# A change to a kernel

A Trainium2 kernel in raw Bass. Each change is traced through the code before it is run; then its result is given, and at the end why.

## The inputs

From the reference program:

~~~python
D_MODEL = 1024
BATCH = 1
SEQ = 512
DEPTH = 2
GRID_W = 64
CTX_LEN = 256
N_MIXERS = 2
N_ATTN_LAYERS = (DEPTH + N_MIXERS - 1) // N_MIXERS
N_RET_LAYERS = DEPTH // N_MIXERS
HEAD_DIM = 64
N_HEADS = D_MODEL // HEAD_DIM
N_KV_HEADS = N_HEADS // 4
GQA_GROUP = N_HEADS // N_KV_HEADS
WINDOW = 128
ATTN_BLOCK = 128
ATTN_PROJ = (N_HEADS + 2 * N_KV_HEADS) * HEAD_DIM
RET_HEADS = D_MODEL // 256
RET_QK_DIM = D_MODEL // RET_HEADS
RET_V_DIM = 2 * D_MODEL // RET_HEADS
RET_VWIDTH = 2 * D_MODEL
RET_CHUNK = 128
RET_PROJ = 2 * D_MODEL + 2 * RET_VWIDTH
D_FF = -(-8 * D_MODEL // (3 * 256)) * 256
ROPE_BASE = 10000.0
EPS = 1e-6
NEG_INF = -1e30
N_GROUPS = 4
GROUP_W = D_MODEL // N_GROUPS
HEADS = 4
HEAD_DIM_2 = GROUP_W // HEADS
CHUNK = 128
DIFF_QK = HEAD_DIM_2 // 2
ROT_HALF = DIFF_QK // 2
ROPE_THETA = 10000.0
Q_BLOCK = 128
D_FF_2 = 2816
G_AU, G_AV, G_BX, G_BB, G_BC, G_CF, G_DQ, G_DK, G_DV = range(9)
IN_COLS = 9 * GROUP_W
KV_COL0 = G_DK * GROUP_W
def setup_inputs(seed=0):
    out = dict(first_inputs(seed))
    for name, value in second_inputs(seed + 1).items():
        if name != "x":
            out[name + "_2"] = value
    return out
def setup_inputs(seed=0):
    import zlib
    import numpy as np
    out = dict(_drawn_inputs(seed))
    spreads = {}
    factors = {'norm1_g': 6.986,
     'norm2_g': 5.839,
     'attn_q_norm': 8.0,
     'attn_k_norm': 8.0,
     'attn_sink': 8.0,
     'ret_gn_g': 8.0,
     'norm1_g_2': 5.331,
     'norm2_g_2': 26.606,
     'gmlp_bs_2': 64.0,
     'lambda_q1_2': 41.89,
     'lambda_k1_2': 5.937,
     'lambda_q2_2': 119.643,
     'lambda_k2_2': 8.0,
     'subln_g_2': 200.0,
     'final_g_2': 23.787,
     'gmlp_ws_2': 2.704}
    for name, (base, spread) in spreads.items():
        noise = np.random.default_rng([zlib.crc32(name.encode()), seed]).standard_normal(out[name].shape)
        drawn = base * np.exp(spread * noise) if base else spread * noise
        out[name] = jnp.asarray(drawn.astype(out[name].dtype))
    for name, factor in factors.items():
        out[name] = (out[name] * factor).astype(out[name].dtype)
    return out
~~~

## The kernel

This version passes the check below. Parts that the changes do not touch are left out, as marked.

~~~python
from contextlib import ExitStack
import concourse.bass as bass
from concourse import mybir
import numpy as np
ALU = mybir.AluOpType
ACT = mybir.ActivationFunctionType
F32 = mybir.dt.float32
F32R = mybir.dt.float32r
BF16 = mybir.dt.bfloat16
AX = mybir.AxisListType.X
P = 128
D = 1024
KT = D // P
S = 512
# ... lines 15 to 19 left out
LAST = [len(c) - 1 for c in CHUNKS]
HALVED = (0, 2)
TAIL_AT = 4
WIDE_DOWN = (0, 4, 4, 3)
EARLY = [(3, v) for v in range(16)]
MORE = ((), (2, 5), (2, 5))
H = 512
RING = 6
Q = 384
NV = 6 * D // P
NA = 6 * D // 512
A0 = 4
EPS = 1e-6
UNIT = KT * P
ALL = ((0, S, 0), (S, T, 1))
IMG = ((0, S, 0),)
U0 = -(S + P)
# ... lines 37 to 43 stand in the diff
        self.handles, self.n = {}, {}
    def handle(self, name):
        if name not in self.handles:
            self.handles[name] = self.ctx.enter_context(self.nc.semaphore(name))
            self.n[name] = 0
        return self.handles[name]
    def up(self, name, event, by=1):
        h = self.handle(name)
        self.n[name] += by
        self.values[name, event] = self.n[name]
        return h, by
# ... lines 55 to 60 stand in the diff
    return (3 if ch == 0 else 0) if l in HALVED else CHUNKS[l][ch]
def halves_order(l, ch):
    js = range(plain(l, ch), CHUNKS[l][ch])
    out = []
    for j in js:
        if j == js[0]:
            out += [(j, 1), (j, 2), (j, 6), (j, 7), (j, 5)]
        elif j < js[-1]:
            out += [(j, 1), (j - 1, 3), (j - 1, 4), (j, 6), (j, 7), (j, 2), (j, 5)]
        else:
            out += [(j, 1), (j - 1, 3), (j - 1, 4), (j, 6), (j, 7), (j, 5), (j, 2), (j, 4), (j, 3)]
    return out
def side(l, j, nj):
    return (nj - 1 - j) % 2 if l in HALVED else 0
def plan_units():
    units, first = [], {}
# ... lines 77 to 97 left out
        self.keys, self.place, self.before, self.pairs = [], {}, {}, []
# ... lines 99 to 144 left out
        self.before[key] = max(held)[1] if held else None
# ... lines 146 to 160 left out
class Memory:
    def __init__(self, nc, ctx, W):
# ... lines 163 to 165 left out
        self.X = t("X", [P, KT, T])
# ... lines 167 to 177 left out
        self.CAC = t("CAC", [P, 2, KT, 32])
        self.CIN = t("CIN", [P, 2, KT, 2])
# ... lines 180 to 182 left out
        self.ONE = t("ONE", [P, P])
        self.EPSC = t("EPSC", [P, 1])
        self.LG = t("LG", [P, 8])
        self.CW = t("CW", [P, 2, FT, 3])
        self.FG = t("FG", [P, KT])
        self.PS = [ctx.enter_context(nc.psum_tensor(f"PS{b}", [P, 1024], F32)) for b in range(4)]
        self.LT = [self.MOD[:, 3, 4 * i:4 * i + 4, :].rearrange("p a b -> p (a b)") for i in range(4)]
# ... lines 190 to 200 left out
    def tile(self, name, shape, dt=F32):
        n = 2 if dt == BF16 else 4
        for s in shape[1:]:
            n *= s
        out = self.nc.alloc_sbuf_tensor_at(name, shape, dt, offset=self.top)
# ... lines 206 to 221 left out
    def first_ada(self, stage):
        self.AR0 = []
        for i, at in enumerate(FIRST_ADA):
            self.top = stage + at
            self.AR0.append(self.tile(f"AR0{i}", [P, 4, 512]))
        self.top = stage + FIRST_ADA[1] + 4 * 2048
        self.EV0 = self.tile("EV0", [P, 512])
    def feed_forward(self):
        t, stage = self.tile, self.top
        self.WK = [t(f"WK{i}", [P, T]) for i in range(4)]
# ... lines 232 to 380 left out
def square_place(M, tag, k):
    return M.SQ4[k - 4] if tag == "1b" else M.WK[k % 2]
# ... lines 383 to 393 left out
    return M.NORM[tag in ("1a", "2a", "3a", "final")][:2]
# ... lines 395 to 398 left out
    return M.NORM[tag in ("1a", "2a", "3a", "final")][2][(KT * g + k) % 5][:, 0:b - a]
# ... lines 400 to 457 left out
                at["up", ch, j] = tiles
# ... lines 459 to 468 left out
def tensor_program(PE, M, on, FIRST):
    PS, HH, HL, WH, WL = M.PS, M.HH, M.HL, M.hi, M.lo
    def product(u, dst, src, nk, segs, after=None, ready=None, between=None):
# ... lines 472 to 474 left out
        hi, lo = src
# ... lines 476 to 509 left out
    def product_tail(u, src, nk, tag, after):
        hi, lo = src
# ... lines 512 to 522 left out
    def mean_part(tag, g, i):
        a, b, _ = groups(tag)[g]
        left = KT - alone(tag)
        PE.wait_ge(*(on("squared", (tag, alone(tag) + i - 1, g)) if i else on("square_summed", piece(tag, alone(tag) - 1, g))))
        t = square_place(M, tag, alone(tag) + i - 1)[:, a:b] if i else M.WK[2][:, a:b]
        mm = PE.matmul(mean_place(PS, tag)[:, a:b], M.ONE[:, :], t, start=(i == 0), stop=(i == left))
# ... lines 529 to 563 left out
                    mm.then_inc(*on.up("product", u + v))
    def product_rows(u, nk, k0, width, tiles, dst, first, last, ready=None, paired=False, event=None, between=None, done=True):
        PE.wait_ge(*on("w_lo", u))
        for at in range(nk * len(tiles)):
            if between:
                between(at)
            k, m = (at // len(tiles), tiles[at % len(tiles)]) if ready else (at % nk, tiles[at // nk])
            if ready and m == tiles[0]:
                PE.wait_ge(*on(ready[0], (*ready[1:], k0 + k)))
            for i, (h, w) in enumerate(((HH, WH), (HH, WL), (HL, WH))):
                mm = PE.matmul(dst(m), h[:, k0 + k, m * P:(m + 1) * P], w(u)[:, k * width:(k + 1) * width],
                               start=(first and k == 0 and i == 0 and not (paired and m % 2)),
                               stop=(last and k == nk - 1 and i == 2 and not (paired and m % 2 == 0)))
            if event and k == nk - 1 and event(m):
                mm.then_inc(*on.up(*event(m)))
        if done:
# ... lines 580 to 586 stand in the diff
                mm = PE.matmul(M.acc[32 * q:32 * q + 32, :], M.CAC[:, l // 2, 4 * half + q, :], buf[half][:, q, :],
                               start=(half == 0), stop=(half == 1))
            mm.then_inc(*on.up("ada_sum", (l, nb, half)))
    def ada_turn(l, nb, ev):
        PE.wait_ge(*on("ada_copied", (l, nb)))
        for s in range(4):
            c = FIRST_PARTS[nb] * 8 + 2 * s
            mm = PE.matmul(M.tr[:, c:c + 2], ev[:, s * P:(s + 1) * P], M.SEL[:, :],
                           start=True, stop=True)
        mm.then_inc(*on.up("ada_turned", (l, nb)))
    def before_part(l, nb):
        return (l, nb - 1) if nb else (l - 1, NA - 1) if l else None
    def first_mean_square():
# ... lines 600 to 609 stand in the diff
        if k == 2:
            ada_turn(0, 2, M.EV0)
            first_part(3)
        if k == 3:
            ada_turn(0, 3, M.EV0)
    def project(l, segs, between=None):
        u = FIRST["out", l]
        if l == 0:
            PE.wait_ge(*on("o_lo", (5, 1)))
        if l:
            product_pair(u, PS, segs, ("mix_lo", l), between)
        for n in range(2 * (l > 0), KT - 2):
            product(u + n, PS[n % 2], (HH, HL), KT, segs, ("x_out", (l, n - 2)) if n > 1 else None)
        product_tail(u + KT - 2, (HH, HL), KT, f"{l}b", [("x_out", (l, n)) for n in (KT - 4, KT - 3)])
    def halves(l, ch):
        up, nj, c0 = FIRST["up", l, ch], CHUNKS[l][ch], start(l, ch)
# ... lines 626 to 714 left out
    def context_mean(k):
        if k == 5:
            PE.wait_ge(*on("context_squared", 0))
            PE.matmul(mean_place(PS, "2a")[:, S:T], M.ONE[:, :], M.WK[2][:, S:T], start=True, stop=True).then_inc(
                *on.up("mean_square", ("2a", 0)))
    def attention():
        u = FIRST["qkv"]
        buf = (flat(M.aV, 0, 8).rearrange("p (a n) -> p a n", a=4), M.aAR)
# ... lines 723 to 728 left out
        def beside(p, at, squares_at, turn_at):
            if at == squares_at and p != 1:
                square_sum(p)
            if at == turn_at and p > 1:
                ada_turn(0, A0 + QK[p], M.aKF)
        product_pair(u, PS, ALL, ("h_lo", "0a", 0), beside_first)
        for p in range(2, 10):
# ... lines 736 to 740 left out
            ada_sum(0, A0 + QK[p], buf, (0, A0 + QK[p] - 1))
        for half in range(2):
# ... lines 743 to 746 left out
        for step in range(HEADS + LAG + 2):
# ... lines 748 to 871 left out
    def mixers(l):
# ... lines 873 to 946 left out
        for step in range(len(heads) + 3):
# ... lines 948 to 975 left out
            else:
                fourier(step - 6 * pace)
            j = step - 2
            if 0 <= j < len(heads):
                PE.wait_ge(*on("d_prob", (l, j)))
                PE.wait_ge(*(on("d_turned", (l, j - 1)) if j else on("dv_copied", (l, 1))))
                if j > 3 and j % 4 == 0:
                    PE.wait_ge(*on("d_out", (l, heads[j - 4][0])))
                for m in range(heads[j][2]):
                    mm = PE.transpose(PS[2][:, m * P:(m + 1) * P], M.dP[0][j % 3][:, m * P:(m + 1) * P], M.dID[:, :])
                mm.then_inc(*on.up("d_transposed", (l, j)))
        def square_sums(k):
            for t in range(2 if k == 2 else 0):
                PE.wait_ge(*on("o_squared", (l, t)))
                PE.wait_ge(*(on("mix_lo", (l, 5)) if t else on("d_out", (l, heads[-1][0]))))
                for a, b, _ in segs:
# ... lines 992 to 999 stand in the diff
    attention()
    project(0, ALL)
    feed_forward(0)
    retention()
    feed_forward(1)
    for l in (2, 3):
        project(l, segments(l), mixers(l))
        feed_forward(l)
    for i in range(2):
        mean_part("final", 1, i)
def scalar_program(AC, M, on, FIRST, W):
    PS, X, HH, MOD = M.PS, M.X, M.HH, M.MOD
    COPY, SQUARE, IDENT, EXP = ACT.Copy, ACT.Square, ACT.Identity, ACT.Exp
    def refill(place):
        for u in W.batch.get(place, ()):
            refill_one(u)
# ... lines 1016 to 1026 left out
    def ada_copy(l, nb, ev):
        AC.wait_ge(*on("ada_sum", (l, nb, 1)))
        if nb:
            AC.wait_ge(*on("ada_turned", (l, nb - 1)))
        AC.activation(ev, M.acc, COPY).then_inc(*on.up("ada_copied", (l, nb)))
    def rsqrt(tag, dst, var, tmp, ready):
        AC.wait_ge(*on(*ready))
        AC.activation(dst, var, ACT.Abs_reciprocal_sqrt, bias=M.EPSC[:, 0:1]).then_inc(*on.up("rsqrt", tag))
        AC.wait_ge(*on("rsqrt", tag))
        AC.activation(tmp, dst, SQUARE, scale=0.5 ** 0.5).then_inc(*on.up("rsqrt_half", tag))
    def square(tag, k, n):
        AC.activation(M.WK[k % 2][:, 0:n], X[:, k, 0:n], SQUARE).then_inc(*on.up("squared", (tag, k)))
# ... lines 1039 to 1043 left out
    def first_norm():
        for k in range(KT):
# ... lines 1046 to 1052 left out
            for a, b, j in ALL:
                i = AC.activation(t[:, a:b], t[:, a:b], IDENT, bias=MOD[:, 0, k, j:j + 1], scale=M.SCL[:, 0, 0, k, j:j + 1])
# ... lines 1055 to 1057 left out
    def tail_square(tag, k, g):
# ... lines 1059 to 1061 left out
        AC.activation(square_place(M, tag, k)[:, a:b], X[:, k, a:b], SQUARE).then_inc(*on.up("squared", (tag, k, g)))
# ... lines 1063 to 1140 left out
    def turned_high(l, n):
        AC.wait_ge(*on("t_raw", (l, n)))
        if n == 3:
            AC.wait_ge(*on("product", FIRST["up", l, 0] + 2 * plain(l, 0) - 1))
            dst, src = HH[:, 0:4, Q:T], M.TF[:, 4:8, 0:Q]
        else:
            dst, src = M.XH[:, n], M.X2[:, :, :] if n == 1 else M.XF[:, n]
        AC.activation(dst, src, COPY).then_inc(*on.up("t_hi", (l, n)))
    def halves(l, ch, ada):
        up, nj, c0 = FIRST["up", l, ch], CHUNKS[l][ch], start(l, ch)
# ... lines 1151 to 1154 left out
        def place(j):
            s = side(l, j, nj)
            return M.WK[2 * s], M.WK[2 * s + 1], half_banks(PS, s)
# ... lines 1158 to 1164 left out
        def silu(j, h):
            SG = place(j)[0][:, h * Q:h * Q + Q]
            AC.wait_ge(*on("joined", (l, c0 + j, 7 if h else 4)))
            AC.activation(SG, SG, ACT.Silu).then_inc(*on.up("gate_half", (l, c0 + j, h)))
# ... lines 1169 to 1172 left out
        def middle(j):
            AC.wait_ge(*on("joined", (l, c0 + j, 4)))
            AC.activation(PS[3][:, 0:T], place(j)[0][:, :], COPY, scale=M.CW[:, l - 2, c0 + j, 1:2]).then_inc(
                *on.up("conv_mid", (l, c0 + j)))
        def conv_silu(j):
            AC.wait_ge(*on("gate_taken_conv", (l, c0 + j)))
            AC.activation(place(j)[0][:, :], PS[3][:, 0:T], ACT.Silu).then_inc(*on.up("gate_silu", (l, c0 + j)))
# ... lines 1180 to 1182 left out
        for q, (_, _) in enumerate(order):
# ... lines 1184 to 1196 left out
            if ch == 0 and i == 1 and j == js[1]:
                AC.wait_ge(*on("cb_load", ada))
                AC.activation(M.CB[:, :, :], M.CB[:, :, :], ACT.Silu).then_inc(*on.up("cb", ada))
# ... lines 1200 to 1221 left out
    def feed_forward(l, ada, tag):
# ... lines 1223 to 1225 left out
        for ch, nj in enumerate(CHUNKS[l]):
            up, down, c0 = FIRST["up", l, ch], FIRST["down", l, ch], start(l, ch)
            for j in range(plain(l, ch)):
                jj, u, s = c0 + j, up + 2 * j, side(l, j, nj)
                SG, HF = M.WK[2 * s], M.WK[2 * s + 1]
# ... lines 1231 to 1237 left out
                if l < 2:
                    AC.activation(SG[:, 0:n], gate[:, 0:n], ACT.Silu).then_inc(*on.up("gate_taken", (l, jj)))
                else:
                    AC.activation(SG[:, 0:n], gate[:, 0:n], COPY, scale=M.CW[:, l - 2, jj, 1:2]).then_inc(*on.up("conv_mid", (l, jj)))
# ... lines 1242 to 1244 left out
                    AC.activation(SG[:, 0:n], SG[:, 0:n], ACT.Silu).then_inc(*on.up("gate_silu", (l, jj)))
                if jj == 0 and ada is not None and l not in HALVED:
                    AC.wait_ge(*on("cb_load", ada))
                    AC.activation(M.CB[:, :, :], M.CB[:, :, :], ACT.Silu).then_inc(*on.up("cb", ada))
# ... lines 1249 to 1257 left out
            if l in HALVED:
                halves(l, ch, ada)
# ... lines 1260 to 1270 left out
    def attention():
        u = FIRST["qkv"]
        def key_high(half):
            src = M.aQ[:, 6 + half, :]
            AC.wait_ge(*on("rope", 8 + half))
            AC.wait_ge(*on("rope_ctx", 8 + half))
            for g in range(2):
                own, other = slice(64 * g, 64 * g + 64), slice(64 - 64 * g, 128 - 64 * g)
                kg = M.aK[:, 2 * half + g, :, :]
                for i, (a, b) in enumerate(((0, L), (L, T))):
                    AC.activation(kg[own, 0, a:b], src[own, a:b], COPY).then_inc(*on.up("k_hi", (half, g, i)))
                    AC.activation(kg[other, 1, a:b], src[own, a:b], COPY).then_inc(*on.up("k_hi2", (half, g, i)))
        for p, n in enumerate(QK):
# ... lines 1284 to 1290 left out
            AC.activation(M.aSQ[:, :], PS[p % 2][:, 0:T], SQUARE).then_inc(*on.up("q_squared", n))
            refill(u + p + 2)
            if n < 8:
                ada_copy(0, A0 + n, M.aKF[:, 0:512])
# ... lines 1295 to 1298 left out
                AC.wait_ge(*on("k_hi2", (n - 6, 1, 1)))
            dst = M.aQ[:, n, S:T] if n < 8 else M.aQ[:, n - 2, 0:L]
            AC.activation(dst, raw[:, S:T], COPY).then_inc(*on.up("rope_ctx", n))
            if p in (3, 4):
                key_high(p - 3)
        def stack(b, g):
            own = slice(64 * g, 64 * g + 64)
            dst = M.aQS[b % 2][:].rearrange("p (t g) n -> p g t n", g=2)
            if b > 1:
                AC.wait_ge(*on("a_scores", 16 * b - 17))
            AC.activation(dst[own, g], M.aQ[own, :, b * P:(b + 1) * P], COPY).then_inc(*on.up("q_hi", (b, g)))
        AC.wait_ge(*on("rope", QK[-1]))
        for g in range(2):
            stack(0, g)
        for v in range(2):
            refill(u + 12 + v)
        for i in range(3):
# ... lines 1316 to 1321 stand in the diff
                w = len(keys(i // 16)) * P
                AC.wait_ge(*on("a_transposed", i))
                if i > 3:
                    AC.wait_ge(*on("a_values", (i - 4) // 2))
                AC.activation(M.aPT[i % 4][:, 0:w], PS[2][:, 0:w], COPY).then_inc(*on.up("a_turned", i))
            i = step
            if i < HEADS:
                b, n = i // 16, i % 16
                w = len(keys(b)) * P
                AC.wait_ge(*on("a_max", i))
                AC.wait_ge(*on("a_sink", i))
                AC.activation(M.aP[i % 4][:, 0:w + 1], M.aP[i % 4][:, 0:w + 1], EXP, bias=M.aNM[:, n:n + 1], scale=-1.0,
                              accum_out=M.aRSM[:, n:n + 1]).then_inc(*on.up("a_exp", i))
                if n in (4, 9) and b < 5:
                    stack(b + 1, n // 9)
            i = step - LAG - 3
# ... lines 1338 to 1343 left out
    def retention():
# ... lines 1345 to 1352 left out
        for h in range(4):
# ... lines 1354 to 1362 left out
            for e in range(2):
                refill(u + 6 + e)
                AC.wait_ge(*on("product", u + 4 + e))
                AC.activation(M.rG[:, e, :], bank(PS, 1 + 2 * e), ACT.Silu).then_inc(*on.up("r_gate", (h, e)))
            refill(u + 8)
            lf, lb = M.LG[:, h:h + 1], M.LG[:, h + 4:h + 5]
            AC.wait_ge(*on("r_dist", (h, 1)))
            AC.activation(M.rDC[:, :], M.rDC[:, :], EXP, scale=lf).then_inc(*on.up("r_decay_exp", (h, 0)))
            AC.activation(M.rTMP, M.rTMP, EXP, scale=lb).then_inc(*on.up("r_decay_exp", (h, 1)))
# ... lines 1372 to 1387 left out
            def gate(e):
                AC.wait_ge(*on("product", u + 8 + e))
                AC.activation(M.rG[:, e, :], bank(PS, 2 * e - 4), ACT.Silu).then_inc(*on.up("r_gate", (h, e)))
# ... lines 1391 to 1396 left out
            for e in range(4):
                AC.wait_ge(*on("r_values", (h, e)))
                AC.activation(M.rSQ[:, e, :], bank(PS, RS_BANKS[e]), SQUARE).then_inc(*on.up("r_squared", (h, e)))
# ... lines 1400 to 1426 left out
    def mixers(l):
# ... lines 1428 to 1438 left out
        for q, t in enumerate((T1, T2)):
            mm = nt // 2
            AC.activation(t[:, 0:mm * L], flat(M.AV, q * mm, (q + 1) * mm), SQUARE).then_inc(*on.up("av_squared", (l, q)))
# ... lines 1442 to 1447 left out
        for p in range(ROWS_AT):
# ... lines 1449 to 1451 left out
            if p == 5:
                AC.wait_ge(*on("lambda_dots", l))
                AC.activation(M.LAM[:, 0:2], M.LAM[:, 0:2], EXP).then_inc(*on.up("lambda_exp", l))
# ... lines 1455 to 1459 left out
        def middle(v):
            AC.wait_ge(*on("conv_product", (l, v)))
            AC.activation(T2[:, 0:n], T1[:, 0:n], COPY, scale=M.SW[:, v, 1:2]).then_inc(*on.up("sconv_mid", (l, v)))
# ... lines 1463 to 1491 left out
        for step in range(len(heads) + 3):
# ... lines 1493 to 1507 left out
            if j < len(heads):
                w = heads[j][2] * P
                for mp in range(2):
                    p = M.dP[mp][j % (3 - mp)][:, 0:w]
                    AC.wait_ge(*on("d_max", (l, j, mp)))
                    AC.activation(p, p, EXP, bias=M.dNM[:, j % 4, mp:mp + 1], scale=-1.0,
                                  accum_out=M.dRL[:, j % 4, mp:mp + 1]).then_inc(*on.up("d_exp", (l, j, mp)))
            if step < 6 * pace and step % pace == pace - 1:
                z_copy(ROWS_AT + step // pace)
            if step in (2 * pace + 1, 5 * pace + 1):
                middle(step // (3 * pace))
            if step >= 6 * pace:
                fourier(step - 6 * pace)
        N = [*M.dP[0], M.dP[1][0]]
        AC.wait_ge(*on("d_out", (l, heads[-1][0])))
        for t in range(2):
            AC.activation(N[t][:, 0:n], M.OD[:, t, 0:n], SQUARE).then_inc(*on.up("o_squared", (l, t)))
        for t in range(2):
            rsqrt(("o", l, t), N[2 + t][:, 0:n], PS[2 + t][:, 0:n], N[t][:, 0:n], ("o_square_sum", (l, t)))
# ... lines 1527 to 1543 stand in the diff
    refill(1)
    ada_copy(0, 1, M.EV0[:, :])
    first_norm()
    attention()
    project(0, "0b", T)
    norm("0b", 0, 1, lambda v, g: ("x_out", (0, KT - 2 + v, g)), FIRST["up", 0, 0])
    feed_forward(0, 1, "1a")
    norm("1a", 1, 0, lambda v, g: ("x_down", (0, LAST[0], KT - 2 + v, g)), FIRST["ret"])
    retention()
    norm("1b", 1, 1, lambda v, g: ("r_out", (3, 2 + v, g)), FIRST["up", 1, 0])
    feed_forward(1, 2, "2a")
    norm_image(FIRST["zin", 2])
    for l in (2, 3):
        n = segments(l)[-1][1]
        mixers(l)
        AC.wait_ge(*on("mix_lo", (l, 7)))
        project(l, f"{l}b", n)
# ... lines 1561 to 1565 left out
def vector_program(VE, M, on, FIRST, W):
    PS, X, HH, HL, MOD, SCL = M.PS, M.X, M.HH, M.HL, M.MOD, M.SCL
# ... lines 1568 to 1573 left out
    def step(ins, event):
        ins.then_inc(*on.up("step", event))
        VE.wait_ge(*on("step", event))
# ... lines 1577 to 1602 left out
    def ada_bias(l):
        VE.wait_ge(*on("ada_taken", ada_order(l - 1)[-1]))
        for j in range(2):
            n = NV if j in ada_columns(l, NV - 1) else 2 * KT
            i = VE.tensor_tensor(MOD[:, l, 0:n, j], MOD[:, l, 0:n, j], M.ADB[:, l, 0:n], ALU.add)
        step(i, ("mod", l, 0))
        scales(l, 0, 0, NV)
    def newton(tag, dst, var, tmp):
        VE.wait_ge(*on("rsqrt_half", tag))
        step(VE.scalar_tensor_tensor(tmp, var, EPS, tmp, ALU.add, ALU.mult), ("newton", tag))
        VE.scalar_tensor_tensor(dst, tmp, 1.5, dst, ALU.subtract, ALU.mult, reverse0=True).then_inc(*on.up("rms", tag))
        VE.wait_ge(*on("rms", tag))
    def first_norm():
        newton("0a", M.RI[:, 0:T], PS[2][:, 0:T], M.RS[:, 0:T])
        def scaled(k):
            if k > 4:
# ... lines 1619 to 1624 stand in the diff
                for j in range(2):
                    i = VE.tensor_tensor(MOD[:, 0, v:v + 4, j], tr[:, v:v + 4, j], M.ADB[:, 0, v:v + 4], ALU.add)
            step(i, ("mod", 0, ("first", k0)))
            for j in range(2):
                i = VE.scalar_tensor_tensor(SCL[:, 0, 0, k0:k0 + 4, j], MOD[:, 0, KT + k0:KT + k0 + 4, j], 1.0,
                                            M.GN[:, 0, 0, k0:k0 + 4], ALU.add, ALU.mult)
            step(i, ("scl", 0, ("first", k0)))
        def low(k):
            VE.wait_ge(*on("h_hi", ("0a", 0, k)))
            VE.tensor_tensor(HL[:, k, :], M.TT[k % 5][:, :], HH[:, k, :].bitcast(F32),
                             ALU.subtract).then_inc(*on.up("h_lo", ("0a", 0, k)))
        scaled(0)
        scaled(1)
        refill(0)
        refill(1)
        finish(0)
# ... lines 1641 to 1653 left out
    def scaled(tag, l, which, g, k):
# ... lines 1655 to 1659 left out
        VE.scalar_tensor_tensor(scaled_tile(M, tag, g, k), X[:, k, a:b], SCL[:, l, which, k, j:j + 1], RI[:, a:b],
# ... lines 1661 to 1729 left out
    def last_norm():
        def scale(g, tiles):
            a, b, _ = groups("final")[g]
            for k in tiles:
                VE.scalar_tensor_tensor(X[:, k, a:b], X[:, k, a:b], M.FG[:, k:k + 1], norm_tiles(M, "final")[0][:, a:b], ALU.mult,
                                        ALU.mult).then_inc(*on.up("final", (k, g)))
        update = down_tail(3, "final")
# ... lines 1737 to 1739 left out
        scale(0, range(4))
        update(0, 1)
        scale(0, range(4, KT))
        update(1, 1)
        root("final", 1)
        scale(1, range(KT))
    def down(l, ch, m, segs, src):
        VE.wait_ge(*on("product", FIRST["down", l, ch] + m))
        for a, b, j in segs:
            i = VE.scalar_tensor_tensor(X[:, m, a:b], src[:, a:b], MOD[:, l, 40 + m, j:j + 1], X[:, m, a:b], ALU.mult, ALU.add)
        i.then_inc(*on.up("x_down", (l, ch, m)))
    def down_tail(l, tag):
        def update(v, g):
# ... lines 1753 to 1755 left out
            VE.scalar_tensor_tensor(X[:, m, a:b], tail_place(PS, tag, v, g), MOD[:, l, 40 + m, j:j + 1], X[:, m, a:b],
                                    ALU.mult, ALU.add).then_inc(*on.up("x_down", (l, LAST[l], m, g)))
        return update
    def out_tail(l):
        def update(v, g):
# ... lines 1761 to 1763 left out
            VE.scalar_tensor_tensor(X[:, n, a:b], tail_place(PS, f"{l}b", v, g), MOD[:, l, 16 + n, j:j + 1], X[:, n, a:b],
                                    ALU.mult, ALU.add).then_inc(*on.up("x_out", (l, n, g)))
        return update
    def retention_tail(v, g):
        a, b, _ = groups("1b")[g]
        VE.wait_ge(*(on("product", FIRST["ret"] + 62 + v) if g else on("tail", ("1b", v))))
        for e in range(2):
            f = 4 + 2 * v + e
            i = VE.scalar_tensor_tensor(X[:, f, a:b], PS[v][:, 512 * g + L * e:512 * g + L * e + L], MOD[:, 1, 16 + f, 0:1],
                                        X[:, f, a:b], ALU.mult, ALU.add)
        i.then_inc(*on.up("r_out", (3, 2 + v, g)))
    def project(l, segs):
        u = FIRST["out", l]
        for n in range(KT - 2):
            VE.wait_ge(*on("product", u + n))
            for a, b, j in segs:
                i = VE.scalar_tensor_tensor(X[:, n, a:b], PS[n % 2][:, a:b], MOD[:, l, 16 + n, j:j + 1], X[:, n, a:b],
# ... lines 1781 to 1786 stand in the diff
        dst, a, b = ((M.XF[:, 0], M.TF[:, 0:4, Q:T], M.TF[:, 0:4, 0:Q]), (M.X2[:, :, :], M.TF[:, 4:8, Q:T], M.XF[:, 0]),
                     (M.XF[:, 2], M.TF[:, 4:8, Q:T], M.TF[:, 0:4, Q:T]),
                     (M.TF[:, 4:8, 0:Q], M.TF[:, 4:8, 0:Q], M.X2[:, :, :]))[n]
        if n in (1, 3):
            VE.wait_ge(*on("t_raw", (l, n // 2)))
        VE.tensor_tensor(dst, a, b, ALU.subtract).then_inc(*on.up("t_raw", (l, n)))
    def turned_low(l, n):
        VE.wait_ge(*on("t_hi", (l, n)))
        if n == 3:
            dst, src, hi = HL[:, 0:4, Q:T], M.TF[:, 4:8, 0:Q], HH[:, 0:4, Q:T]
        else:
            dst, src, hi = M.XL[:, n], M.X2[:, :, :] if n == 1 else M.XF[:, n], M.XH[:, n]
        VE.tensor_tensor(dst, src, hi.bitcast(F32), ALU.subtract).then_inc(*on.up("t_lo", (l, n)))
    def weight_sum(u, i):
        up, gate, SF, before = M.WR[u % 3], M.WR[(u + 1) % 3], M.SF, W.pair_before[u]
        if before is not None and i != 7:
# ... lines 1803 to 1814 left out
    def halves(l, ch, ada):
        up, nj, c0 = FIRST["up", l, ch], CHUNKS[l][ch], start(l, ch)
# ... lines 1817 to 1821 left out
        def place(j):
            s = side(l, j, nj)
            return M.WK[2 * s], M.WK[2 * s + 1], half_banks(PS, s)
# ... lines 1825 to 1865 left out
        for q in range(len(order)):
# ... lines 1867 to 1906 left out
            if i == 1 and ("up", ch, j) in slots:
                if ch == 0:
                    VE.wait_ge(*on("cb", ada))
                ada_tiles(l, slots["up", ch, j])
# ... lines 1911 to 1922 left out
    def feed_forward(l, ada):
        segs = segments(l)
        n = segs[-1][1]
        slots = ada_slots(l) if ada is not None else {}
        for ch, nj in enumerate(CHUNKS[l]):
            up, first, c0 = FIRST["up", l, ch], FIRST["down", l, ch], start(l, ch)
            for j in range(plain(l, ch)):
                jj, u, s = c0 + j, up + 2 * j, side(l, j, nj)
                SG, HF = M.WK[2 * s], M.WK[2 * s + 1]
# ... lines 1932 to 1946 left out
                if ada is not None and l not in HALVED:
                    if jj == 0:
                        VE.wait_ge(*on("cb", ada))
                    ada_tiles(l, slots["up", ch, j][:1])
# ... lines 1951 to 1972 left out
                if ada is not None and l not in HALVED:
                    ada_tiles(l, slots["up", ch, j][1:])
            if l in HALVED:
                halves(l, ch, ada)
            for m in range(KT if ch < LAST[l] else KT - 1 if l == 1 else KT - 2):
# ... lines 1978 to 1991 left out
                if ada is not None:
                    ada_tiles(l, slots.get(("down", ch, m), ()))
                if ada is not None and ch == LAST[l] and m == 0:
                    ada_bias(ada)
    def attention():
        u = FIRST["qkv"]
        VE.wait_ge(*on("table", "attention"))
        def key_low(half):
            src = M.aQ[:, 6 + half, :]
            for g in range(2):
                own, other = slice(64 * g, 64 * g + 64), slice(64 - 64 * g, 128 - 64 * g)
                kg = M.aK[:, 2 * half + g, :, :]
                for i, (a, b) in enumerate(((0, L), (L, T))):
                    hi = kg[own, 0, a:b].bitcast(F32)
                    VE.wait_ge(*on("k_hi", (half, g, i)))
                    VE.tensor_tensor(kg[own, 1, a:b], src[own, a:b], hi, ALU.subtract)
                    VE.tensor_tensor(kg[other, 0, a:b], src[own, a:b], hi, ALU.subtract).then_inc(*on.up("k_lo", (half, g, i)))
# ... lines 2009 to 2020 left out
            if n in (6, 7):
                VE.wait_ge(*on("k_hi2", (n - 6, 1, 1)))
                VE.wait_ge(*on("k_lo", (n - 6, 1, 1)))
            dst = M.aQ[:, n, 0:S] if n < 8 else M.aQ[:, n - 2, L:T]
            VE.tensor_tensor(dst, raw[:, 0:S], M.aT2[:, :], ALU.add).then_inc(*on.up("rope", n))
            if p in (3, 4):
                key_low(p - 3)
        def stack(b, g):
            own, other = slice(64 * g, 64 * g + 64), slice(64 - 64 * g, 128 - 64 * g)
            dst = M.aQS[b % 2][:].rearrange("p (t g) n -> p g t n", g=2)
            VE.wait_ge(*on("q_hi", (b, g)))
            VE.tensor_tensor(dst[other, g], M.aQ[own, :, b * P:(b + 1) * P], dst[own, g].bitcast(F32),
                             ALU.subtract).then_inc(*on.up("q_stacked", (b, g)))
        VE.wait_ge(*on("rope", QK[-1]))
        for g in range(2):
            stack(0, g)
        ada_finish(0, 2, 4 * A0, NV)
# ... lines 2038 to 2043 stand in the diff
        VE.wait_ge(*on("aSK", 0))
        for at in range(HEADS + LAG + 5):
            i = at
            if i < HEADS:
                b, n = i // 16, i % 16
                w = len(keys(b)) * P
                VE.wait_ge(*on("a_scores", i))
                m0 = P if b == 0 or b > 3 else 0
                if i > 3:
                    VE.wait_ge(*on("a_transposed", i - 4))
                VE.tensor_tensor_reduce(M.aP[i % 4][:, 0:w], PS[n % 2][:, 0:w], M.aMK[:, m0:m0 + w], -0.125,
                                        M.aSK[:, n:n + 1], ALU.add, ALU.min, M.aNM[:, n:n + 1]).then_inc(*on.up("a_max", i))
            i = at - 1
            if 0 <= i < HEADS:
                b, n = i // 16, i % 16
                w = len(keys(b)) * P
                VE.wait_ge(*on("a_exp", i))
# ... lines 2061 to 2073 left out
    def retention():
# ... lines 2075 to 2096 left out
        for h in range(4):
# ... lines 2098 to 2189 left out
            for n in range(4 if h < 3 else 2):
                half = n % 2
                VE.wait_ge(*on("product", o + n))
                for v in range(2):
                    f = 2 * n + v
                    i = VE.scalar_tensor_tensor(X[:, f, 0:S], PS[half][:, 512 * v:512 * v + 512], MOD[:, 1, 16 + f, 0:1],
                                                X[:, f, 0:S], ALU.mult, ALU.add)
                i.then_inc(*on.up("r_out", (h, n)))
                refill(o + 2 + n)
    def mixers(l):
# ... lines 2200 to 2225 left out
            VE.tensor_scalar(LAM[:, 2:3], LAM[:, 2:3], lam0, -1.0, ALU.add, ALU.mult).then_inc(*on.up("step", ("lambda", l, 2)))
            VE.tensor_scalar(M.SLG[:, :], M.SLG[:, :], 1.0 - lam0, None, ALU.mult).then_inc(*on.up("step", ("subln", l)))
# ... lines 2228 to 2281 left out
        def low(k, a, b, src, event):
            VE.wait_ge(*on("mix_hi", event))
            VE.tensor_tensor(HL[:, k, a:b], src, HH[:, k, a:b].bitcast(F32), ALU.subtract).then_inc(*on.up("mix_lo", event))
# ... lines 2285 to 2315 left out
                step(VE.reciprocal(sums, sums), ("d_sum", l, j))
                VE.tensor_tensor(sums[:, 1:2], sums[:, 1:2], LAM[:, 2:3], ALU.mult)
                step(VE.tensor_scalar(p0[:, 0:w], p0[:, 0:w], sums[:, 0:1], None, ALU.mult), ("d_first", l, j))
                VE.scalar_tensor_tensor(p0[:, 0:w], p1[:, 0:w], sums[:, 1:2], p0[:, 0:w], ALU.mult,
                                        ALU.add).then_inc(*on.up("d_prob", (l, j)))
            if 0 < at <= 6 * pace and at % pace == 0:
                refill(u + mix_place(ROWS_AT + at // pace - 1) + 2)
            for v in range(2):
                if at in (pace * (3 * v + 2), pace * (3 * v + 2) + 2):
                    conv(v, (at - pace * (3 * v + 2)) // 2)
                if at == pace * (3 * v + 3):
                    conv(v, 2)
            fourier(at - 6 * pace)
        N = [*M.dP[0], M.dP[1][0]]
        for t in range(2):
            newton(("o", l, t), N[2 + t][:, 0:n], PS[2 + t][:, 0:n], N[t][:, 0:n])
            VE.scalar_tensor_tensor(M.OD[:, t, 0:n], M.OD[:, t, 0:n], M.SLG[:, 0:1], N[2 + t][:, 0:n],
# ... lines 2333 to 2343 stand in the diff
        step(VE.tensor_tensor(s1, s1, z, ALU.mult), "log2")
        step(VE.tensor_tensor(s2, s1, s1, ALU.mult), "log3")
        step(VE.tensor_scalar(series, s2, 1.0 / 17, 1.0 / 15, ALU.mult, ALU.add), "log4")
        for n in (13, 11, 9, 7, 5, 3, 1):
            step(VE.tensor_tensor(series, series, s2, ALU.mult), ("log5", n))
            step(VE.tensor_scalar(series, series, 1.0 / n, None, ALU.add), ("log6", n))
        step(VE.tensor_tensor(series, series, s1, ALU.mult), "log7")
        step(VE.tensor_scalar(LG, LG, 0.0, None, ALU.min), "log8")
        step(VE.scalar_tensor_tensor(LG, series, -2.0, LG, ALU.mult, ALU.add), "log9")
# ... lines 2353 to 2360 stand in the diff
    norm("0b", 0, 1, out_tail(0), FIRST["up", 0, 0])
    feed_forward(0, 1)
    norm("1a", 1, 0, down_tail(0, "1a"), FIRST["ret"])
    retention()
    norm("1b", 1, 1, retention_tail, FIRST["up", 1, 0])
    feed_forward(1, 2)
    norm_image(FIRST["zin", 2])
    for l in (2, 3):
        mixers(l)
        project(l, segments(l))
        norm(f"{l}b", l, 1, out_tail(l), FIRST["up", l, 0])
        feed_forward(l, 3 if l == 2 else None)
        if l == 2:
            norm("3a", 3, 0, down_tail(2, "3a"), FIRST["zin", 3])
    last_norm()
def pool_program(PO, M, on, dram):
    X, WK = M.X, M.WK
    def squares(tag, n):
        PO.memset(WK[2][:, 0:n], 0.0).then_inc(*on.up("square_summed", (tag, -1)))
# ... lines 2380 to 2383 left out
        for event, a, b, k in pieces:
            PO.wait_ge(*on("squared", event))
            PO.wait_ge(*on("square_summed", done))
            PO.tensor_tensor(WK[2][:, a:b], WK[2][:, a:b], WK[k % 2][:, a:b], ALU.add).then_inc(*on.up("square_summed", event))
            done = event
    def modulation(f, n):
        order = ada_order(f)
        if n == 0:
            PO.dma_start(flat(M.CB, 0, 2), dram["cb"][min((f + 1) // 2, 1)]).then_inc(*on.up("cb_load", f + 1, 16))
        if n > 1:
            PO.wait_ge(*on("ada_taken", order[n - 2]))
        l, v = order[n]
        PO.dma_start(M.AT[n % 2][:, :], dram["adat"][l - 1, v]).then_inc(*on.up(f"mod_load{n % 2}", (l, v), 16))
    def feed_forward(l):
        PO.wait_ge(*(on("t_lo", (l, 3)) if l in HALVED else on("h_lo", (f"{l}b", 1, KT - 1))))
        for n in range(len(ada_order(l))):
            modulation(l, n)
    def context_square(k):
        SUM = WK[2][:, S:T]
        if k == 0:
            PO.wait_ge(*on("x_load", 1))
            PO.tensor_tensor(SUM, X[:, 0, S:T], X[:, 0, S:T], ALU.mult).then_inc(*on.up("context_step", 0))
            return
        t = WK[k % 2][:, S:T]
        if k > 2:
            PO.wait_ge(*on("context_step", (k - 2, 1)))
        PO.tensor_tensor(t, X[:, k, S:T], X[:, k, S:T], ALU.mult).then_inc(*on.up("context_step", (k, 0)))
        PO.wait_ge(*on("context_step", (k, 0)))
        i = PO.tensor_tensor(SUM, SUM, t, ALU.add)
        i.then_inc(*(on.up("context_step", (k, 1)) if k < KT - 1 else on.up("context_squared", 0)))
    def attention():
        PO.wait_ge(*on("aSK", 0))
        for i in range(HEADS):
            w, n = len(keys(i // 16)) * P, i % 16
            if i > 3:
                PO.wait_ge(*on("a_transposed", i - 4))
            PO.tensor_copy(M.aP[i % 4][:, w:w + 1], M.aSK[:, n:n + 1]).then_inc(*on.up("a_sink", i))
    for t, name in ((M.CIN, "cin"), (M.SEL, "sel"), (M.LG, "decay"), (M.ADB, "adb"), (M.GN, "gn"), (M.FG, "finalg"), (M.CW, "ffnconv")):
# ... lines 2422 to 2428 stand in the diff
    feed_forward(0)
    PO.wait_ge(*on("d_lo", (0, LAST[0], CHUNKS[0][-1] - 1)))
    squares("1a", T)
    PO.wait_ge(*on("y_lo", (3, 3)))
    squares("1b", S)
    for n in range(len(ada_order(1))):
        modulation(1, n)
        if 8 <= n < 16:
            context_square(n - 8)
    PO.wait_ge(*on("d_lo", (1, LAST[1], CHUNKS[1][-1] - 1)))
    squares("2a", S)
    for l in (2, 3):
        segs = segments(l)
        PO.wait_ge(*on("mix_lo", (l, 7)))
        squares(f"{l}b", segs[-1][1])
        if l == 2:
            feed_forward(2)
        PO.wait_ge(*on("d_lo", (l, LAST[l], CHUNKS[l][-1] - 1)))
        squares("3a" if l == 2 else "final", segs[-1][1])
def sync_program(SP, M, on, FIRST, W, dram, out):
    def load(u):
        if u >= len(W.units):
            return
        tensor, i, n = W.units[u]
        if u > 2:
            for use in W.last_uses(u - 3):
                SP.wait_ge(*on(*use))
        SP.dma_start(M.WR[u % 3][:, 0:n], dram[tensor][i]).then_inc(*on.up(f"load{u % 3}", u, 16))
    def ada(l, nb, half, buf, after=None):
# ... lines 2458 to 2464 stand in the diff
    def feed_forward(l):
        for ch in range(len(CHUNKS[l])):
            for u in range(FIRST["up", l, ch], FIRST["down", l, ch] + KT):
                load(u + 3)
    xt = dram["xt"].rearrange("p (k t) -> p k t", k=KT)
    for q in range(4):
        SP.dma_start(M.X[:, 2 * q:2 * q + 2, :], xt[:, 2 * q:2 * q + 2, :]).then_inc(*on.up(f"x_load{q}", 0, 16))
# ... lines 2472 to 2479 stand in the diff
                        (M.aQG[:, :], dram["qkgain"])))
    u = FIRST["qkv"]
    buf = (M.aV[:, :, :].rearrange("p (a b) n -> p a (b n)", b=2), M.aAR[:, :, :])
    for n in range(12):
        part = {0: 0}.get(n, n - 2 if 2 < n < 10 else None)
        if part is not None:
            for half in range(2):
                ada(0, A0 + part, half, buf, (0, A0 + part - 1))
        if n == 0:
            load(2)
        load(u + n + 3)
    SP.wait_ge(*on("rope", QK[-1]))
    SP.wait_ge(*on("rope_ctx", QK[-1]))
    SP.wait_ge(*on("ada_sum", (0, NA - 1, 1)))
    for t, src in ((M.aSK[:, :], dram["sink"]), (M.aMK[:, 0:P], dram["mask"][:, 3 * P:4 * P]),
                   (M.aMK[:, 4 * P:5 * P], dram["mask"][:, 5 * P:6 * P])):
        SP.dma_start(t, src).then_inc(*on.up("mask", 0, 16))
# ... lines 2497 to 2503 left out
    for h in range(4):
        for n in range(16):
            if n == 2:
# ... lines 2507 to 2512 left out
                if h == 1:
                    SP.wait_ge(*on("h_lo", ("1a", 1, KT - 1)))
                    SP.dma_start(M.X[:, :, S:T], dram["xc2"].rearrange("p (k t) -> p k t", k=KT)).then_inc(*on.up("x_load", 1, 16))
# ... lines 2516 to 2545 left out
    for g, (a, b, _) in enumerate(groups("final")):
        for k in range(KT):
            SP.wait_ge(*on("final", (k, g)))
            SP.dma_start(out[k][:, a:b], M.X[:, k, a:b]).then_inc(*on.up("stored", 0, 16))
# ... lines 2550 to 2552 left out
    half = dim // 4
# ... lines 2554 to 2559 left out
def layout(x):
    f = np.float32
    a = {k: np.asarray(v) for k, v in x.items()}
    def cols(v):
        v = v.reshape(*v.shape[:-1], -1, P)
# ... lines 2565 to 2568 left out
    cin = np.stack([np.stack([a["c"][0], a["c_ctx"]], 0), np.stack([a["c_2"][0], a["c_ctx_2"]], 0)], 0)
    d["cin"] = cin.reshape(2, 2, KT, P).transpose(3, 0, 2, 1).reshape(P, -1)
# ... lines 2571 to 2574 left out
    sel = np.zeros((P, 2), f)
    for q in range(4):
        for j in range(2):
            sel[32 * q + j, j] = 1
    d["sel"] = sel
    w = np.concatenate([a["ada_w"], a["w_ada_2"]], 0)
    d["ada"] = w[0].reshape(2, 4, P, 12, 512).transpose(3, 0, 2, 1, 4)[FIRST_PARTS].reshape(24, P, 4, 512)
# ... lines 2582 to 2584 left out
    def units(w, kt):
        n = w.shape[1] // P
# ... lines 2587 to 2677 left out
def kernel(**inputs):
# ... lines 2679 to 2681 left out
    nc = program({k: v.shape for k, v in arrays.items()},
# ... lines 2683 to 2686 left out
~~~

## The check

Each version is built for the chip and then run in the instruction-level simulator with its race detector on. The run must end, and the outputs must be finite and agree with the reference within bounds. A version can fail by a data race, a semaphore race, a deadlock, NaN or inf, wrong values, a read of memory that it has not written, or a refusal by the build. The simulator fills memory that was never written with NaN and refuses most reads of bytes that still belong to an earlier tile.

## Change 1, to the kernel above

~~~diff
--- before.py
+++ after.py
@@ -37,7 +37,7 @@
 NU = L + S - U0
 NB = 5 * P + 1
 FIRST_PARTS = [0, 2, 1, *range(3, NA)]
-FIRST_ADA = (30720, 38912, 63488, 87584)
+FIRST_ADA = (30720, 38912, 49152, 57344, 65536, 73728, 87584, 95776)
 class Signals:
     def __init__(self, nc, ctx, values, final):
         self.nc, self.ctx, self.values, self.final = nc, ctx, values, final
@@ -55,6 +55,8 @@
     def __call__(self, name, event):
         v = self.values[name, event] if self.final else self.values.get((name, event), 1)
         return self.handle(name), v
+def ada_slot(nb, half):
+    return 2 * (nb if nb < A0 else nb % 2) + half
 def start(l, ch):
     return sum(CHUNKS[l][:ch])
 def plain(l, ch):
@@ -580,7 +582,7 @@
             mm.then_inc(*on.up("product", u))
     def ada_sum(l, nb, buf, before):
         for half in range(2):
-            PE.wait_ge(*on(f"ada_load{2 * (nb % 2) + half}", (l, nb)))
+            PE.wait_ge(*on(f"ada_load{ada_slot(nb, half)}", (l, nb)))
             if half == 0 and before is not None:
                 PE.wait_ge(*on("ada_copied", before))
             for q in range(4):
@@ -600,10 +602,10 @@
         for k in range(KT):
             PE.wait_ge(*on("squared", ("0a", k)))
             for a, b, _ in ALL:
-                mm = PE.matmul(PS[2][:, a:b], M.ONE[:, :], M.WK[k % 3][:, a:b], start=(k == 0), stop=(k == KT - 1))
+                mm = PE.matmul(PS[2][:, a:b], M.ONE[:, :], M.WK[k % 4][:, a:b], start=(k == 0), stop=(k == KT - 1))
             mm.then_inc(*on.up("x_square_sum", k))
     def first_part(nb):
-        ada_sum(0, nb, M.AR0[2 * (nb % 2):2 * (nb % 2) + 2], before_part(0, nb))
+        ada_sum(0, nb, M.AR0[2 * nb:2 * nb + 2], before_part(0, nb))
     def beside_first(k):
         if k == 1:
             first_part(2)
@@ -992,8 +994,9 @@
                     mm = PE.matmul(PS[2 + t][:, a:b], M.dBD[:, :], (M.dP[0][0], M.dP[0][1])[t][:, a:b], start=True, stop=True)
                 mm.then_inc(*on.up("o_square_sum", (l, t)))
         return square_sums
+    PE.wait_ge(*on("c_zero", 0))
+    first_mean_square()
     PE.wait_ge(*on("c_ready", 0))
-    first_mean_square()
     for nb in range(2):
         first_part(nb)
         ada_turn(0, nb, M.EV0)
@@ -1316,6 +1319,8 @@
             AC.wait_ge(*(on("v_rows", i) if i < 2 else on("product", u + 11)))
             a = (2, 4, 0)[i]
             AC.activation(flat(M.aV, a, a + 2), bank(PS, V_PLACES[i]), COPY).then_inc(*on.up("aV", i))
+        AC.wait_ge(*on("step", "abs"))
+        AC.activation(M.LT[0], M.LT[1], EXP, scale=-1.0).then_inc(*on.up("decay_exp", 0))
         for step in range(HEADS + LAG + 4):
             i = step - LAG
             if 0 <= i < HEADS:
@@ -1527,17 +1532,15 @@
         for t in range(2):
             AC.wait_ge(*on("o_scaled", (l, t)))
             AC.activation(HH[:, 6 + t, 0:n], M.OD[:, t, 0:n], COPY).then_inc(*on.up("mix_hi", (l, 6 + t)))
-    AC.wait_ge(*on("c_zero", 0))
-    AC.wait_ge(*on("small", 0))
-    AC.activation(M.CAC[:, :, :, 0:2], M.CIN[:, :, :, :], ACT.Silu).then_inc(*on.up("c_ready", 0))
-    AC.wait_ge(*on("step", "abs"))
-    AC.activation(M.LT[0], M.LT[1], EXP, scale=-1.0).then_inc(*on.up("decay_exp", 0))
     for k in range(KT):
         if k % 2 == 0:
             AC.wait_ge(*on(f"x_load{k // 2}", 0))
-        if k > 2:
-            AC.wait_ge(*on("x_square_sum", k - 3))
-        AC.activation(M.WK[k % 3][:, :], X[:, k, :], SQUARE).then_inc(*on.up("squared", ("0a", k)))
+        if k > 3:
+            AC.wait_ge(*on("x_square_sum", k - 4))
+        AC.activation(M.WK[k % 4][:, :], X[:, k, :], SQUARE).then_inc(*on.up("squared", ("0a", k)))
+    AC.wait_ge(*on("c_zero", 0))
+    AC.wait_ge(*on("c_load", 0))
+    AC.activation(M.CAC[:, :, :, 0:2], M.CIN[:, :, :, :], ACT.Silu).then_inc(*on.up("c_ready", 0))
     rsqrt("0a", M.RI[:, 0:T], PS[2][:, 0:T], M.RS[:, 0:T], ("x_square_sum", KT - 1))
     ada_copy(0, 0, M.EV0[:, :])
     refill(0)
@@ -1619,6 +1622,7 @@
                 VE.wait_ge(*on("h_lo", ("0a", 0, k - 5)))
             VE.tensor_tensor(M.TT[k % 5][:, :], X[:, k, :], M.RI[:, :], ALU.mult).then_inc(*on.up("h_scaled", ("0a", 0, k)))
         def finish(k0):
+            VE.wait_ge(*on("small", 0))
             VE.wait_ge(*on("ada_turned", (0, 1 + k0 // 2)))
             tr = M.tr.rearrange("p (v j) -> p v j", j=2)
             for v in (k0, KT + k0):
@@ -1781,6 +1785,8 @@
                                             ALU.mult, ALU.add)
             i.then_inc(*on.up("x_out", (l, n)))
             refill(u + n + 2)
+            if l == 0 and n == 1:
+                log_sigmoid()
     def turned(l, n):
         tag = f"{l}b"
         VE.wait_ge(*on("h_whole", (tag, 1, 3 if n == 0 else KT - 1)))
@@ -2038,6 +2044,7 @@
         for v in range(2):
             refill(u + 12 + v)
         VE.wait_ge(*on("rope_ctx", QK[-1]))
+        log_sigmoid_abs()
         VE.memset(M.aMK[:, P:4 * P], 0.0)
         VE.wait_ge(*on("mask", 0))
         VE.tensor_scalar(M.aSK[:, :], M.aSK[:, :], -1.0, None, ALU.mult).then_inc(*on.up("aSK", 0))
@@ -2333,11 +2340,13 @@
                                     ALU.mult, ALU.mult).then_inc(*on.up("o_scaled", (l, t)))
         for t in range(2):
             low(6 + t, 0, n, M.OD[:, t, 0:n], (l, 6 + t))
+    def log_sigmoid_abs():
+        s1, LG = M.LT[1], M.LG[:, :]
+        step(VE.tensor_scalar(s1, LG, -1.0, None, ALU.mult), "neg")
+        step(VE.tensor_tensor(s1, s1, LG, ALU.max), "abs")
     def log_sigmoid():
         z, s1, s2, series = M.LT
         LG = M.LG[:, :]
-        step(VE.tensor_scalar(s1, LG, -1.0, None, ALU.mult), "neg")
-        step(VE.tensor_tensor(s1, s1, LG, ALU.max), "abs")
         VE.wait_ge(*on("decay_exp", 0))
         step(VE.tensor_scalar(s1, z, 2.0, None, ALU.add), "log0")
         step(VE.reciprocal(s1, s1), "log1")
@@ -2353,8 +2362,6 @@
     VE.memset(M.ONE[:, :], 1.0 / D)
     VE.memset(M.EPSC[:, :], EPS)
     VE.memset(M.CAC[:, :, :, :], 0.0).then_inc(*on.up("c_zero", 0))
-    VE.wait_ge(*on("small", 0))
-    log_sigmoid()
     first_norm()
     attention()
     project(0, ALL)
@@ -2422,7 +2429,8 @@
         ap = t[:, :] if len(t.shape) == 2 else t[:].rearrange(
             {3: "p a b -> p (a b)", 4: "p a b c -> p (a b c)"}[len(t.shape)])
         src = dram[name]
-        PO.dma_start(ap, src if len(src.shape) == 2 else src.rearrange("p a b c -> p (a b c)")).then_inc(*on.up("small", 0, 16))
+        PO.dma_start(ap, src if len(src.shape) == 2 else src.rearrange("p a b c -> p (a b c)")).then_inc(
+            *on.up("c_load" if name == "cin" else "small", 0, 16))
     attention()
     PO.wait_ge(*on("o_lo", (5, 1)))
     squares("0b", T)
@@ -2458,7 +2466,7 @@
         if after is not None:
             SP.wait_ge(*on("ada_sum", (*after, half)))
         SP.dma_start(buf[half], dram["ada"][(nb + l * NA) * 2 + half]).then_inc(
-            *on.up(f"ada_load{2 * (nb % 2) + half}", (l, nb), 16))
+            *on.up(f"ada_load{ada_slot(nb, half)}", (l, nb), 16))
     def table(name, loads):
         for t, src in loads:
             SP.dma_start(t, src).then_inc(*on.up("table", name, 16))
@@ -2472,8 +2480,8 @@
     buf = [t[:, :, :] for t in M.AR0]
     for nb in range(A0):
         for half in range(2):
-            ada(0, nb, half, buf[2 * (nb % 2):2 * (nb % 2) + 2], (0, nb - 2) if nb > 1 else None)
-        if nb == 0:
+            ada(0, nb, half, buf[2 * nb:2 * nb + 2])
+        if nb == 1:
             load(0)
             load(1)
     table("attention", ((M.aCOS[:, :], dram["cos64"]), (M.aSIN[:, :], dram["sin64"]), (M.aBD[:, :], dram["bd64"]),
~~~

### Trace

1. The hunks in order.
   - `FIRST_ADA`: four staging offsets become eight.
   - `ada_slot`: a new map from (part, half) to the semaphore `ada_load{0..7}`. It is used by PE `ada_sum` and SP `ada`.
   - `first_mean_square`: WK index k % 3 becomes k % 4.
   - `first_part`: now takes `AR0[2*nb:2*nb+2]`.
   - PE start: waits `c_zero`, runs the mean square, then waits `c_ready`.
   - AC attention: receives the `step`/"abs" wait and the `decay_exp` EXP.
   - AC start: squares come first, over four WK tiles. The Silu into CAC follows and waits `c_load` instead of `small`.
   - VE `finish`: gains a wait on `small`.
   - VE `project`: calls `log_sigmoid` at l == 0, n == 1. VE attention calls `log_sigmoid_abs`. The starting wait on `small` goes away.
   - Pool: the "cin" load increments `c_load`; the other six still increment `small`.
   - SP: the four first parts load without `after`, and `load(0)`, `load(1)` come after nb == 1.

2. Staging space. Each AR0 tile is 4 * 512 * 4 = 8192 bytes. The tiles span 30720..38912, 38912..47104, then EV0 47104..49152, then 49152..57344, ..65536, ..73728, ..81920, and 87584..95776, ..103968. No two overlap, and EV0 ends exactly where tile 2 starts. Whether other early tiles lie in 49152..81920 or above 95776 is decided by layout lines left out. The printed lines show no conflict.

3. Part loads. nb = 0 uses slots 0, 1 and buffers 0, 1. nb = 1 uses 2, 3; nb = 3 uses 6, 7. Each buffer is written once in this stage, so dropping `after` leaves no write over a buffer still to be read. For nb = 4, `ada_slot` gives 2 * 0 + half, so semaphores 0 and 1 rise from 16 to 32. Can that increment meet the wait for 16? SP waits `ada_sum` (0, 3, half) before issuing, and PE passed the nb = 0 wait before that. nb = 5 takes slots 2 and 3 after `ada_sum` (0, 4). The count of each semaphore stays ordered.

4. WK reuse. k = 0..3 write WK[0..3] with no wait. k = 4 waits `x_square_sum` 0, the last reader of WK[0]; k = 7 waits sum 3, the reader of WK[3]. PE reads WK[k % 4] after `squared` k. The indices agree on both sides.

5. Constants for the mean square. PE reads M.ONE, written by a VE memset ahead of the CAC memset that raises `c_zero`. PE waits `c_zero` first. AC waits `c_zero` before the Silu, hence before `rsqrt` reads EPSC. Both constants are covered.

6. The silu of c. AC waits `c_zero` and `c_load` = 16, one DMA, and then reads CIN and writes CAC. PE waits `c_ready` before `ada_sum` reads CAC. That path is ordered.

7. The log-sigmoid move. `log_sigmoid_abs` reads M.LG on VE, which passed `small` in `finish(0)`. AC waits "abs" after the aV copies, and VE reaches it after `rope_ctx`, which AC raised earlier. `log_sigmoid` waits `decay_exp`, raised ahead of the AC attention steps. No cycle appears here. LT lives in MOD layer 3, and layer 3 modulation is made after `project(0)`, so the values are not overwritten in between. LG is first consumed in retention, after `project(0)`.

8. Which readers lost the old `small` wait? The loads under it are SEL, LG, ADB, GN, FG and CW.
   - ADB and GN are read by VE in `finish`, after its new wait. LG is closed in step 7. FG and CW are read much later on VE or after VE events.
   - SEL is read by PE in `ada_turn`: `PE.matmul(M.tr[:, c:c + 2], ev[:, s * P:(s + 1) * P], M.SEL[:, :], ...)`.

   Before the change, PE waited `c_ready`, AC raised that only after `AC.wait_ge(*on("small", 0))`, and `small` covered all seven loads including SEL.

9. Is SEL covered by another path now? Before `ada_turn(0, 0, M.EV0)`, PE waits `c_zero` (VE memsets), `squared` (AC, from x loads), `c_ready` (AC, from `c_zero` and `c_load`), `ada_load0` and `ada_load1` (SP DMAs), and `ada_copied` (0, 0), raised by AC after `ada_sum` and `rsqrt`. AC's `rsqrt` depends on `x_square_sum`. None of these follows `small`. VE's new wait stands in `finish`, and what VE contributes earlier, `rms` and `h_scaled` among it, does not include it. Moreover `finish(0)` itself waits `ada_turned` (0, 1), which comes after the SEL reads of parts 0 and 1.

10. Could `c_load` imply the SEL load, both being issued from Pool in sequence? The order is cin first, then sel, so the cin completion precedes in issue order and says nothing of sel. The Trainium skill's DMA page also says that DMAs through the same queue or engine are not ordered, and that the completion semaphore is the ordering to use. The SEL write therefore has no ordering with the PE reads for parts 0 and 1.

11. Timing. SEL is tiny, and PE reads it only after eight squares and two part sums, so the bytes probably have landed and the values would be right. The detector looks for the missing edge, and that edge is missing on every schedule. A read of unwritten SEL would need a very late DMA.

12. Weighing. The slot map, the WK rotation and the decay move close, while staging overlap rests on unprinted layout. The certain fault is the unordered SEL load against the PE `ada_turn` read. The forecast is a data race reported on M.SEL.

Verdict before the run: it fails with a data race (chance of passing: 4 in 100).

### Result

The version failed with a data race.

~~~text
RaceCondition: Single-core race (core 0)
READ(SEL_64) without proper synchronization with prior op WRITE(SEL_64) that updates small to 16, but this READ only waited on small >= 0. The prior op is SDMA packets on SWDGE queue 0 (qPoolDynamic) engines 0,1,2,3,4,5,6,7,8,9,10,11,12,13,14,15 (#1 on engine 0).
Prior Instruction I-31079 :  PL DMACopy out=[dt.float32@SEL_64_set:[[2, 128], [1, 2]]] in=[dt.float32@in_sel_set:[[2, 128], [1, 2]]] queue=qPoolDynamic mode=Copy oob_is_err=True cce_op=AluOpType.bypass single_packet=False ant_dge_precooked=False  update:S[small]+=16
Current Instruction I-254 :  PE Matmult wait:S[ada_copied]>=1 out=[dt.float32@PS3_set+512:[[1024, 128], [1, 2]]] in=[dt.float32@SEL_64_set:[[2, 128], [1, 2]], dt.float32@EV0_78_set:[[512, 128], [1, 128]]] start_tensor_calc=True stop_tensor_calc=True tile_size=(128, 128) tile_position=(0, 0) 
~~~

## Trying a fix

Steps 8 to 10 found it: WRITE(SEL_64) raises `small`, while the PE read I-254, the `ada_turn` behind `ada_copied` >= 1, has `small` >= 0. A repair must order SEL before that read; counting it in `c_load` uses the `c_ready` path and spares waiting for five other loads.

~~~diff
--- before.py
+++ after.py
@@ -2431,5 +2431,5 @@
         src = dram[name]
         PO.dma_start(ap, src if len(src.shape) == 2 else src.rearrange("p a b c -> p (a b c)")).then_inc(
-            *on.up("c_load" if name == "cin" else "small", 0, 16))
+            *on.up("c_load" if name in ("cin", "sel") else "small", 0, 16))
     attention()
     PO.wait_ge(*on("o_lo", (5, 1)))
~~~

`c_load` now ends at 32, so the scalar wait counts both full DMAs before `c_ready`, and PE waits `c_ready` before every `ada_turn`. `small` falls to 80, which `finish` waits for in full. No wait closes a cycle. The remaining risk is a second fault hidden so far: the enlarged staging may overlap attention tiles whose layout is left out. The printed orders look sound, so passing is likelier than not. Chance of passing: 82 in 100.

The patched version passed the check.

The pass confirms that `c_load` at 32 orders both loads before `c_ready`; the patched version was not run on a chip. The patch cures the fault. The Silu, which reads only CIN, now also waits for the SEL load. The forecast's worry about attention tiles guessed at left-out layout, and no overlap was reported. No hunk was tested alone.

## Why change 1 failed

Before the change, `AC.wait_ge(*on("small", 0))` stood ahead of the Silu that raises `c_ready`, and the final value of `small` covered all seven loads, so PE inherited SEL through `c_ready`. After the change the scalar engine waits for `c_load` there, which counts the `cin` load alone. The deciding rule is on the Trainium skill's DMA page: a DMA's data is known to have landed once its full completion count has arrived. The count of `cin` is not the count of `sel`, and `sel` is issued after `cin`, so even completion in issue order would not cover it. Nothing else orders the load on a chip either, so a late SEL load could give a wrong modulation.

The trace in hindsight. The forecast of the trace was right. Steps 8 and 9 decided it, and step 10 rightly refused issue order as an ordering.

Step 11 is false in "only after eight squares and two part sums": the loop runs `first_part(nb)` and then `ada_turn(0, nb, M.EV0)`, so the first SEL read follows one part sum. The remark that the bytes "probably have landed" was a guess.

Step 2 rested on left-out layout lines. The patched version passes with the same `FIRST_ADA`, which settles that doubt for the simulator.

To carry over. When one load leaves a semaphore shared by several, list every buffer the old wait covered and every engine that inherited it through a chain, here PE through `c_ready`. Then find for each first read a path that includes that buffer's own completion count.
